# A change to a kernel

A Trainium2 kernel in Tile. Each change is traced through the code before it is run; then its result is given, and at the end why.

## The inputs

From the reference program:

~~~python
D_MODEL = 1024
BATCH = 1
SEQ = 1024
DEPTH = 2
N_MIXERS = 2
HEAD_DIM = 64
MIX_HEADS = 12
MEM_HEADS = 4
MIX_WIDTH = MIX_HEADS * HEAD_DIM
MEM_WIDTH = MEM_HEADS * HEAD_DIM
MEM_TOKENS = 256
MLA_Q_RANK = 384
MLA_KV_RANK = 256
MLA_NOPE_DIM = 64
MLA_ROPE_DIM = 32
MLA_V_DIM = 64
MLA_QK_DIM = MLA_NOPE_DIM + MLA_ROPE_DIM
ROPE_BASE = 10000.0
Q_BLOCK = 128
RWKV_DECAY_RANK = 64
RWKV_A_RANK = 64
RWKV_GATE_RANK = 160
RWKV_GN_EPS = 64e-5
D_FF = 4 * D_MODEL
LN_EPS = 1e-5
RMS_EPS = 1e-6
ALPHA = (2.0 * DEPTH) ** 0.25
BETA = (8.0 * DEPTH) ** -0.25
N_MLA_LAYERS = (DEPTH + 1) // 2
N_RWKV_LAYERS = DEPTH // 2
MLA_IN_COLS = MLA_Q_RANK + MLA_KV_RANK + MLA_ROPE_DIM + MEM_WIDTH
RWKV_TM_COLS = 3 * MIX_WIDTH + RWKV_DECAY_RANK + RWKV_A_RANK + RWKV_GATE_RANK
RWKV_IN_COLS = RWKV_TM_COLS + MEM_WIDTH
kernel_name = "mla_rwkv7_interleaved_deepnorm_memory"
~~~

The reference program's inputs, by name, type and shape:

~~~text
x: float32 [1, 1024, 1024]
mem: float32 [1, 256, 1024]
positions: int32 [1, 1024]
mem_ln_g: float32 [1024]
mem_ln_b: float32 [1024]
w_mem_kv: float32 [1024, 512]
mla_w_in: float32 [1, 1024, 928]
mla_q_norm: float32 [1, 384]
mla_w_q_up: float32 [1, 384, 1152]
mla_kv_norm: float32 [1, 256]
mla_w_kv_up: float32 [1, 256, 1536]
rwkv_w_in: float32 [1, 1024, 2848]
rwkv_mu: float32 [1, 2592]
rwkv_w0: float32 [1, 768]
rwkv_w2: float32 [1, 64, 768]
rwkv_a0: float32 [1, 768]
rwkv_a2: float32 [1, 64, 768]
rwkv_g2: float32 [1, 160, 768]
rwkv_k_k: float32 [1, 768]
rwkv_k_a: float32 [1, 768]
rwkv_r_k: float32 [1, 12, 64]
rwkv_gn_g: float32 [1, 768]
rwkv_gn_b: float32 [1, 768]
w_out: float32 [2, 1024, 1024]
ln1_g: float32 [2, 1024]
ln1_b: float32 [2, 1024]
w_ff1: float32 [2, 1024, 4096]
w_ff2: float32 [2, 4096, 1024]
ln2_g: float32 [2, 1024]
ln2_b: float32 [2, 1024]
~~~

## The kernel

This version passes the check below. Parts that the changes do not touch are left out, as marked.

~~~python
import math
from contextlib import ExitStack
import numpy as np
import concourse.bass as bass
import concourse.tile as tile
from concourse import mybir
from concourse._compat import with_exitstack
F32 = mybir.dt.float32
F32R = mybir.dt.float32r
BF16 = mybir.dt.bfloat16
I32 = mybir.dt.int32
AF = mybir.ActivationFunctionType
ALU = mybir.AluOpType
AX = mybir.AxisListType
PSUM = bass.MemoryType.PSUM
DRAM = bass.MemoryType.DRAM
P = 128
T = 1024
D = 1024
KT = D // P
H = 512
NPAIR = 6
NFF = 4096 // P
NM = 256
CH = 64
# ... lines 26 to 32 left out
_COLS = {}
# ... lines 34 to 51 left out
class Trunk:
    def __init__(self, ctx, tc, a, out):
        self.ctx, self.tc, self.nc, self.a, self.out = ctx, tc, tc.nc, a, out
        nc = self.nc
        pool = lambda name, bufs=1, **k: ctx.enter_context(tc.tile_pool(name=name, bufs=bufs, reuse_waits="tile", **k))
        self.cp = pool("consts")
# ... lines 58 to 61 left out
        self.wr = pool("wraw", 2)
        self.wrs, self.rn = [self.wr], 0
        self.sm = pool("small", 2)
        self.pad(self.sm, 64)
        self.dp = ctx.enter_context(tc.tile_pool(name="scratch", bufs=1, space=DRAM))
        cp = self.cp
# ... lines 68 to 79 left out
        self.Xh, self.Xl = (Halves(*(self.x_tile(part, j) for j in range(2))) for part in "hl")
# ... lines 81 to 83 left out
    def load_split(self, src, shape, pool=None):
        nc = self.nc
        raw = self.raw()
# ... lines 87 to 97 left out
    def split_pair(self, pool=None):
        if pool is None:
            pool = self.wps[self.wn % len(self.wps)]
            self.wn += 1
        return [pool.tile([P, 1024], F32R, name=n, tag=n) for n in ("whi", "wlo")]
    def more_weights(self, stack, name):
        wx = stack.enter_context(self.tc.tile_pool(name=name, bufs=2, reuse_waits="tile"))
        wy = stack.enter_context(self.tc.tile_pool(name=name + "r", bufs=1, reuse_waits="tile"))
        self.wps, self.wrs = [self.wp, wx], [self.wr, self.wr, wy]
# ... lines 107 to 109 left out
    def raw(self):
        self.rn += 1
        return self.wrs[self.rn % len(self.wrs)].tile([P, 1024], F32, name="wraw", tag="wraw")
    def split(self, hi, lo, src):
        h = self.nc.scalar.copy(hi, src)
        l = self.nc.vector.tensor_sub(lo, src, f32(hi))
        return h.ins, l.ins
    def mm3(self, ps, wh, wl, xh, xl, first, last):
        mm = self.nc.tensor.matmul
        mm(ps, wh, xh, start=first, stop=False)
        mm(ps, wh, xl, start=False, stop=False)
        mm(ps, wl, xh, start=False, stop=last)
# ... lines 122 to 130 left out
        for _ in range(3):
# ... lines 132 to 135 left out
    def scale_rows(self, r, g, b, add=None, mul=None):
        (mul or self.nc.gpsimd).tensor_mul(r, r, g)
        (add or self.nc.gpsimd).tensor_add(r, r, b)
# ... lines 139 to 141 left out
    def last_layernorm(self, r, g, b, w, dst):
        nc = self.nc
        y, t = self.row_scale(r)
        A, B = slice(0, 640), slice(640, D)
# ... lines 146 to 165 left out
        for _ in range(3):
# ... lines 167 to 184 left out
        for _ in range(3):
# ... lines 186 to 205 left out
        cs = slice(tt * P, (tt + 2) * P)
# ... lines 207 to 254 left out
        for half in range(2):
# ... lines 256 to 283 left out
        hs = slice(half * H, (half + 1) * H)
# ... lines 285 to 293 left out
        raw = self.raw()[:, cs]
# ... lines 295 to 298 left out
        R, C, S = slice(64, P), slice(64, 96), slice(96, P)
# ... lines 300 to 309 left out
        c1 = 6.28125
# ... lines 311 to 321 left out
    def mla(self):
        nc, a, sm = self.nc, self.a, self.sm
        self.o_d = self.dp.tile([D, T], F32, name="o_d0")
        with ExitStack() as so:
            pool = lambda st, name, bufs=1, **k: st.enter_context(self.tc.tile_pool(name=f"at_{name}", bufs=bufs, reuse_waits="tile", **k))
# ... lines 327 to 335 left out
            with ExitStack() as s:
# ... lines 337 to 364 left out
                    ms = sm.tile([P, 8], F32, name="ms", tag=f"ms{tag}")
# ... lines 366 to 449 left out
                for t in range(KT):
                    ts_ = slice(t * P, (t + 1) * P)
# ... lines 452 to 457 left out
            with ExitStack() as s:
# ... lines 459 to 463 left out
                pst = pool(s, "qpst", 2, space=PSUM)
# ... lines 465 to 467 left out
                for b in range(4):
                    eng = nc.vector if b < 2 else nc.gpsimd
# ... lines 470 to 478 left out
                def project_k(pr):
                    kb = 2 * (pr % 2)
                    wh, wl = self.load_split(kv[:, :, pr * P : (pr + 1) * P], (2, P))
                    for h in range(2):
                        hs = slice(h * H, (h + 1) * H)
# ... lines 484 to 491 left out
                def project_q(pr, h):
                    hs = slice(h * H, (h + 1) * H)
# ... lines 494 to 511 left out
                for u in range(2 * NPAIR):
                    pr, half = u // 2, u % 2
                    qs, kb = nxt, 2 * (pr % 2)
# ... lines 515 to 518 left out
                    for i in range(4 * half, 4 * half + 4):
# ... lines 520 to 523 left out
                        for hds in [(0, 1)] if i < 4 else [(0,), (1,)]:
                            nh = len(hds)
                            w0 = T // nh
# ... lines 527 to 554 left out
                            for g, hd in enumerate(hds):
                                b0 = g * KT // nh
                                for j0 in range(0, i + 1, 4):
                                    jn = min(4, i + 1 - j0)
                                    pt = pst.tile([P, 4, P], F32, name="ps_pt", tag="pt")
# ... lines 560 to 565 left out
                                pts.append(PT[:, b0 : b0 + i + 1, :])
# ... lines 567 to 569 left out
                                nc.tensor.matmul(po[64 * hd : 64 * hd + 64, i4 * P : (i4 + 1) * P], V[:, j, (2 * pr + hd) * 64 : (2 * pr + hd + 1) * 64],
                                                 pts[hd][:, j, :], start=j == 0, stop=j == i)
                        if i4 == 3:
                            (self.put_direct if pr in (0, 1, 2, 5) else put_dram)(pr, i // 4, po)
                for kt in (3, 4, 6, 7):
                    self.fetch_o(kt)
    def rwkv(self, rows_src):
        nc, a, sm = self.nc, self.a, self.sm
        res_src = self.dp.tile([T, D], F32, name="x2_d")
        NC = QT // CH
        self.o_d = self.dp.tile([D, T], F32, name="o_d1")
        lo_d = self.dp.tile([NPAIR, 3 * P, T], F32, name="lo_d")
        q_d = self.dp.tile([P, 2, T], F32, name="q_d")
        rkv_d = self.dp.tile([NPAIR, 3 * P, T], F32, name="rkv_d")
        w_in = a["w_in1"].rearrange("(k p) f -> p k f", p=P)
        with ExitStack() as so:
            pool = lambda st, name, bufs=1, **k: st.enter_context(self.tc.tile_pool(name=f"rw_{name}", bufs=bufs, reuse_waits="tile", **k))
            cp = pool(so, "c")
# ... lines 588 to 590 left out
            psm = pool(so, "psm", 1, space=PSUM)
            psms = [psm]
            self.pad(cp, 256)
            omu = cp.tile([P, 21], F32, name="omu")
            oka = cp.tile([P, 6], F32, name="oka")
            c0 = _COLS["mu"]
            nc.vector.tensor_scalar(omu, self.vec[:, c0 : c0 + 21], -1.0, 1.0, op0=ALU.mult, op1=ALU.add)
            c0 = _COLS["ka"]
            nc.vector.tensor_scalar(oka, self.vec[:, c0 : c0 + 6], -1.0, 1.0, op0=ALU.mult, op1=ALU.add)
            carry = {}
            def in_proj(w, h):
                hs = slice(h * H, (h + 1) * H)
# ... lines 603 to 704 left out
            def fill(n):
                for _ in range(n):
                    if next(pieces, 0) == 0:
                        break
            with ExitStack() as s:
                ip = pool(s, "lora")
                tp = pool(s, "lt", 3)
                psms.append(pool(s, "psm2", 2, space=PSUM))
                psms.append(psms[-1])
                psl = pool(s, "psl", 3, space=PSUM)
                wl = ip.tile([P, 4, 768], F32, name="wl")
                nc.sync.dma_start(wl, a["w_lora"].rearrange("k p f -> p k f"))
                r32 = lambda name, n=T: ip.tile([P, n], F32R, name=name)
                full = lambda name, bufs=1: tp.tile([P, H], F32, name=name, bufs=bufs)
                Ws = [r32(f"ws{i}", 768) for i in range(5)]
                wt = r32("wt", 768)
                Xs_ = {c: (r32(f"{c}h"), r32(f"{c}l")) for c in ("w", "a", "g")}
                Xg = r32("x32")
                af = pool(s, "aff")
                gb = [af.tile([P, D], F32, name=f"aff{i}") for i in range(2)]
                for i in range(2):
                    nc.sync.dma_start(gb[i], a["rows"][2 + i : 3 + i, :].broadcast_to([P, D]))
# ... lines 727 to 733 stand in the diff
                def low_rank():
                    with ExitStack() as st:
                        for ins in self.anchors:
                            st.enter_context(self.tc.issue_after(ins))
                        for i in (0, 1, 3):
                            w = Ws[i]
# ... lines 740 to 746 left out
                        self.split(Ws[2], Ws[4], wl[:, 2, :])
                for h, m in ((h, m) for h in range(2) for m in range(3)):
# ... lines 749 to 752 left out
                    hs = slice(h * H, (h + 1) * H)
# ... lines 754 to 765 left out
                    else:
# ... lines 767 to 769 left out
                        xt = tp.tile([P, H], F32R, name="xt", bufs=1)
                        nc.scalar.copy(Xg[0:64, hs], x2[0:64, :])
                        nc.scalar.copy(xt[64:P, :], x2[64:P, :])
                        nc.vector.tensor_sub(Xg[64:P, hs], x2[64:P, :], f32(xt[64:P, :]))
                for p in range(NPAIR):
                    pc = slice(p * P, (p + 1) * P)
                    for h in range(2):
                        hs = slice(h * H, (h + 1) * H)
                        for j, bias in enumerate(("w0", "a0", None)):
                            ps = psl.tile([P, H], F32, name="ps_l", tag="l")
                            st = tp.tile([P, H], F32, name="l_st", tag="l_st")
                            if bias:
                                xh, xl = Xs_["wa"[j]]
                                nc.tensor.matmul(ps, Ws[j][:, pc], xh[:, hs], start=True, stop=False)
                                nc.tensor.matmul(ps, Ws[j][:, pc], xl[:, hs], start=False, stop=True)
                                nc.scalar.activation(st, ps, AF.Sigmoid, bias=self.col(bias, p))
# ... lines 786 to 797 stand in the diff
                kp = pool(s, "k")
                lp = pool(s, "ld", 2)
                tp = pool(s, "t")
                up = pool(s, "u", 2)
                psg = pool(s, "psg", 2, space=PSUM)
                psi = pool(s, "psi", 2, space=PSUM)
                psq = pool(s, "psq", 1, space=PSUM)
                psx = pool(s, "psx", 1, space=PSUM)
                A, B = slice(0, 64), slice(64, P)
                HD = ((A, 0), (B, 1))
                cm = kp.tile([P, 8, P], F32, name="cm")
                nc.sync.dma_start(cm.rearrange("p a b -> p (a b)"), a["consts"][:, 1664:2688])
                MM, blk, B16 = (cm[:, i, :] for i in (0, 2, 3))
# ... lines 811 to 830 left out
                def prepare(n):
# ... lines 832 to 836 left out
                    d["N"], d["R"] = (up.tile([P, 2, NC, CH], F32, name=c) for c in "NR")
# ... lines 838 to 934 left out
                def invert(n):
                    d = DU[n]
                    U8 = 2 * NC
                    N = d["N"]
# ... lines 939 to 962 left out
                    d["X"] = X = up.tile([P, 2, NC, CH], F32, name="X")
# ... lines 964 to 981 left out
                def sequence(n):
                    d = DU[n]
                    ark, Rm, bkt, W, X, pC = (d[k] for k in ("ark", "R", "bkt", "W", "X", "pC"))
# ... lines 985 to 988 left out
                    yq = psq.tile([P, 2, NC, CH], F32, name="ps_y", tag="y")
                    first = []
# ... lines 991 to 1036 left out
                def finish(n):
                    d = DU.pop(n)
                    pa, gs = d["pa"], d["gs"]
                    y8 = d["yd"].rearrange("p u c i -> p (u c) i")
                    gt = tp.tile([P, 2, QT], F32, name="gt")
                    nc.sync.dma_start(gt, lo_d[pa : pa + 2].rearrange("u (j i) t -> i u j t", i=P)[:, :, 2, gs])
                    mn = sm.tile([P, 8], F32, name="mn")
                    vr = sm.tile([P, 8], F32, name="vr")
                    nc.vector.tensor_reduce(mn, y8, axis=AX.X, op=ALU.add)
                    nc.vector.tensor_scalar(mn, mn, 1.0 / CH, None, op0=ALU.mult)
                    nc.vector.tensor_sub(y8, y8, mn[:, :, None].broadcast_to([P, 8, CH]))
                    ysq = tp.tile([P, 8, CH], F32, name="ysq", tag="o")
                    nc.scalar.activation(ysq, y8, AF.Square)
                    nc.vector.tensor_reduce(vr, ysq, axis=AX.X, op=ALU.add)
                    nc.vector.tensor_scalar(vr, vr, 1.0 / CH, 64e-5, op0=ALU.mult, op1=ALU.add)
                    rs2 = self.rsqrt(vr, 8, "gn")
                    nc.vector.tensor_mul(y8, y8, rs2[:, :, None].broadcast_to([P, 8, CH]))
                    o = tp.tile([P, 2, QT], F32, name="o", tag="o")
                    for u in range(2):
                        po = psx.tile([64, NC, P], F32, name="ps_yo", tag="x")
                        for c in range(NC):
                            nc.tensor.transpose(po[:, c, :], d["yd"][:, u, c, :], self.ident)
                        for R, hd in HD:
                            j = 2 * (pa + u) + hd
                            nc.scalar.activation(c3(o[R, u, :]), po[:, :, R], AF.Identity, scale=self.col("gng", j)[0:64, :], bias=self.col("gnb", j)[0:64, :])
                    nc.gpsimd.tensor_add(o, o, d["bv"])
                    nc.gpsimd.tensor_mul(o, o, gt)
                    nc.sync.dma_start(self.o_d[pa * P : (pa + 2) * P, gs].rearrange("(u i) t -> i u t", i=P), o)
                N = 2 * NPAIR
# ... lines 1066 to 1088 left out
    def out_part(self, psm, R, tt, nh, ks, wo, first):
        nc = self.nc
        ts_, ns = slice(tt * P, (tt + 1) * P), slice(nh * H, (nh + 1) * H)
        ps = psm.tile([P, H], F32, name="ps_o", tag="mm")
# ... lines 1093 to 1098 left out
    def out_row(self, pso, R, tt, ks, wo, first):
        nc = self.nc
        ts_ = slice(tt * P, (tt + 1) * P)
        ps = pso.tile([P, D], F32, name="ps_o", tag="o2")
        for nh in range(2):
            ns = slice(nh * H, (nh + 1) * H)
            for k, (wh, wl) in zip(ks, wo):
                self.mm3(ps[:, ns], self.Xh[:, k, ts_], self.Xl[:, k, ts_], wh[:, ns], wl[:, ns], k == ks[0], k == ks[-1])
        if first:
# ... lines 1108 to 1110 left out
    def out_and_ff(self, layer, res_src, res_dst, last, R=None):
        nc, a = self.nc, self.a
        n_d = self.dp.tile([T, D], F32, name=f"n_d{layer}")
        h_d = self.dp.tile([7 * NFF // 2 * P, H], F32, name=f"h_d{layer}")
        h_rows = lambda k, p, n=1: h_d[(k * NFF // 2 + p) * P : (k * NFF // 2 + p + n) * P, :]
        A11_, A12_, A22_, S1_, S2_, S3_, S4_ = range(7)
        pool_of = lambda st: lambda name, bufs=1, **k: st.enter_context(self.tc.tile_pool(name=f"{name}{layer}", bufs=bufs, reuse_waits="tile", **k))
        wv = a["w_ff1"][layer].rearrange("(k p) f -> p k f", p=P)
        quad = lambda t: t.rearrange("p (a b) -> p a b", b=P)
# ... lines 1120 to 1126 stand in the diff
            def slot_pair():
                return slot(), slot()
            np_ = s1 = None
            with ExitStack() as s1:
                pool = pool_of(s1)
                np_ = pool("nw")
                tp = pool("tb")
                new = lambda i, dt=F32R: np_.tile([P, 4, T], dt, name=f"N{i}", tag=f"N{i}")
                TB = [tp.tile([P, 4, 1024], F32R, name=f"TB{i}") for i in range(2)]
                blk = lambda t: t.rearrange("p a (b c) -> p (a b) c", c=H)
# ... lines 1137 to 1143 stand in the diff
                    for k in range(4):
                        for i, (x, y) in enumerate(((0, 0), (0, 1), (1, 0))):
                            yield nc.tensor.matmul(ps, A[x][:, k, :], B[y][:, k, :], start=fresh and k == 0 and i == 0,
                                                   stop=k == 3 and i == 2, skip_group_check=True)
# ... lines 1148 to 1165 stand in the diff
                    def norm(tt):
                        self.normalise2(rows_of(tt))
                        nc.sync.dma_start(n_d[tt * P : (tt + 2) * P, :].rearrange("(t p) d -> p t d", p=P), rows_of(tt))
                    def first_half(tt):
                        cs, es, i = span(tt)
                        norm(tt)
                        for q, K in enumerate((K0, K1)):
                            self.columns(rows_of(tt), q, pst, B0[q][i], 2 * layer)
# ... lines 1174 to 1180 stand in the diff
                        split(T3, es, t)
# ... lines 1182 to 1191 stand in the diff
                        region = new
                        for tt in range(KT):
                            nc.sync.dma_start(R[:, tt, :], res_src[tt * P : (tt + 1) * P, :])
                        wo = []
                        for k in range(8):
                            to = (TB[k // 2][:, 2 * (k % 2), :], TB[k // 2][:, 2 * (k % 2) + 1, :]) if k < 4 else slot_pair() if k < 6 else self.split_pair()
                            wo.append(self.load_into(a["w_out"][layer, k * P : (k + 1) * P, :], *to))
# ... lines 1199 to 1208 left out
                    else:
                        K1 = new(0), new(1)
                        region = lambda i: self.x_tile("hl"[i], 1)
                        part, wo = [(6, 0), (7, 1), (4, 2), (5, 3)], self.wo
                        for k, _ in part[2:]:
                            wo.append(self.load_into(a["w_out"][layer, k * P : (k + 1) * P, :], *slot_pair()))
                        for tt in range(KT):
                            if tt == 6:
                                self.fetch_o(4, 2, slice(QT * 3, T))
                                self.fetch_o(5, 3, slice(QT * 3, T))
                            self.out_row(pso, R, tt, range(4), wo, False)
                            if tt % 2:
                                (first_half if tt < 4 else norm)(tt - 1)
                            if tt == 3:
                                ahead(0)
                                ahead(1)
                    s4.close()
# ... lines 1226 to 1237 stand in the diff
                            nc.scalar.copy(c, A)
                            yield from products(B, we[p]["A12"], B21, True)
                            nc.vector.tensor_add(c, c, B)
                            As.append(A)
                            todo.append(p)
                    stream = early()
                    def fill(*counts):
                        def between(g):
# ... lines 1246 to 1296 stand in the diff
                    nc.vector.scalar_tensor_tensor(t, t, 0.0, t, op0=ALU.max, op1=ALU.mult)
                def relu2_act(t, src=None):
                    nc.scalar.activation(t, t if src is None else src, AF.Relu)
                    nc.scalar.activation(t, t, AF.Square)
                def first(p, w):
                    A, B = bank(psB, "ps_f"), bank(psB, "ps_f2")
                    product(A, w["A11"], B11, True)
                    cq.append(slot(F32))
                    c = cq[p][:, 0:H]
                    nc.scalar.copy(c, A)
                    product(B, w["A12"], B21, True)
                    nc.vector.tensor_add(c, c, B)
                    relu2_act(c)
                    store(A11_, p, c)
# ... lines 1311 to 1323 left out
                def final(p, w, A, u, C):
                    c, q = cq[p][:, 0:H], cq[p][:, H:]
                    product(A, w["S4"], B22, False)
                    k, v = buffer(), buffer()
                    relu2_act(k, A)
                    product(C, w["A22"], T4, False)
                    nc.vector.tensor_add(u, u, C)
                    relu2(u)
                    store(A12_, p, u)
                    nc.vector.tensor_add(q, k, q)
                    store(S1_, p, q)
                    nc.vector.tensor_sub(k, c, k)
                    store(S3_, p, k)
                    nc.vector.tensor_sub(c, q, c)
                    store(S2_, p, c)
                    nc.vector.tensor_sub(v, u, c)
                    store(S4_, p, v)
                for p in todo:
                    relu2(cq[p][:, 0:H])
# ... lines 1343 to 1349 stand in the diff
                    m = middle(p, w, A)
                    if held and p < EARLY:
# ... lines 1352 to 1378 stand in the diff
                t = slot(F32)
                nc.sync.dma_start(t, a["rows"][i + j : i + j + 1, :].broadcast_to([P, D]))
# ... lines 1381 to 1524 stand in the diff
        self.split(hi, lo, raw)
        return hi, lo
def pack(inputs):
    f = lambda n: np.ascontiguousarray(inputs[n])
    colz = lambda v, n: np.ascontiguousarray(v.reshape(n, P).T)
    x = f("x")[0]
    vec = np.zeros((P, NCOL), np.float32)
    def put(name, m):
        vec[:, _COLS[name] : _COLS[name] + m.shape[1]] = m
# ... lines 1534 to 1536 left out
    wr = f("rwkv_w_in")[0]
    z96 = lambda m: np.concatenate([m, np.zeros(m.shape[:-1] + (96,), np.float32)], axis=-1)
    cut = lambda m: [m[..., 2304:2432], m[..., 2432:2560], z96(m[..., 2560:2592])]
    rkv = lambda m: [m[..., j * 768 + p * P : j * 768 + (p + 1) * P] for p in range(NPAIR) for j in range(3)]
    w_in1 = np.concatenate(cut(wr) + [wr[:, 2592:2848]] + rkv(wr), axis=-1)
# ... lines 1542 to 1589 left out
    rows = np.stack([f("ln1_g")[0], f("ln1_b")[0], f("ln2_g")[0], f("ln2_b")[0],
# ... lines 1591 to 1607 left out
def kernel(**inputs):
# ... lines 1609 to 1613 left out
    for name, v in packed.items():
        v = np.ascontiguousarray(v)
        arrays[f"in_{name}_dram"] = v
        args.append(nc.dram_tensor(f"in_{name}_dram", v.shape, mybir.dt.from_np(v.dtype), kind="ExternalInput").ap())
    args.append(nc.dram_tensor("out_0_dram", (T, D), F32, kind="ExternalOutput").ap())
# ... lines 1619 to 1622 left out
~~~

## The check

Each version is built for the chip and then run in the instruction-level simulator with its race detector on. The run must end, and the outputs must be finite and agree with the reference within bounds. A version can fail by a data race, a semaphore race, a deadlock, NaN or inf, wrong values, a read of memory that it has not written, or a refusal by the build. The simulator fills memory that was never written with NaN and refuses most reads of bytes that still belong to an earlier tile. Tile gives a tile its slot at its first write; tiles of one tag take their slots in the order in which the code first writes them, while other ready work may be reordered; a deadlock over slots is found when the kernel is built.

## Change 1, to the kernel above

~~~diff
--- before.py
+++ after.py
@@ -727,7 +727,7 @@
                 def affine(t):
                     x = af.tile([P, D], F32, name="affx", tag="affx", bufs=2)
                     nc.sync.dma_start(x, rows_src[t * P : (t + 1) * P, :])
-                    self.scale_rows(x, *gb)
+                    self.scale_rows(x, *gb, nc.vector, nc.vector)
                     nc.sync.dma_start(res_src[t * P : (t + 1) * P, :], x)
                 ws = {}
                 wx = pool(s, "wx", side="right")
@@ -786,12 +786,12 @@
                             else:
                                 xh, xl = Xs_["g"]
                                 self.mm3(ps, Ws[2][:, pc], Ws[4][:, pc], xh[:, hs], xl[:, hs], True, False)
-                                nc.tensor.matmul(ps, Ws[3][:, pc], Xg[:, hs], start=False, stop=True)
+                                m_l = nc.tensor.matmul(ps, Ws[3][:, pc], Xg[:, hs], start=False, stop=True).ins
                                 nc.vector.tensor_copy(st, ps)
                             nc.sync.dma_start(lo_d[p][j * P : (j + 1) * P, hs], st)
-                    affine(p)
-                for t in (6, 7):
-                    affine(t)
+                    if p < 4:
+                        with self.tc.issue_after(m_l):
+                            affine(4 + p)
                 fill(12)
                 psms[:] = [psm]
             with ExitStack() as s:
@@ -1120,7 +1120,7 @@
         T0, T1 = slice(0, H), slice(H, T)
         with ExitStack() as s:
             pool = pool_of(s)
-            cps = [pool("cp", 2)]
+            cp = pool("cp").tile([P, 2, H], F32, name="cpair")
             pst = pool("pstr", 2, space=PSUM, side="right")
             slp = pool("sl", 4)
             slot = lambda dt=F32R: slp.tile([P, 1024], dt, name="slot", tag="slot")
@@ -1137,7 +1137,7 @@
                 T2, T3 = ([blk(TB[i][:, 2 * j : 2 * j + 2, :]) for i in range(2)] for j in range(2))
                 K0 = self.Xh.t[0], self.Xl.t[0]
                 psA = pool_of(s1)("psA", 2, space=PSUM, side="right")
-                SR, we, EARLY = [], [], 4
+                SR, we, cq, EARLY = [], [], [], 4
                 pin = self.tc.keep_in_program_order
                 bank = lambda p, name: p.tile([P, H], F32, name=name, tag="mm")
                 def products(ps, A, B, fresh):
@@ -1148,18 +1148,54 @@
                 def ahead(p):
                     if not SR:
                         SR.append(region(0))
-                    raw = self.wr.tile([P, 1024], F32, name="wraw", tag="wraw")
+                    cq.append(slot(F32))
+                    raw = cq[p] if p >= 2 else self.wr.tile([P, 1024], F32, name="wraw", tag="wraw")
                     nc.sync.dma_start(quad(raw), wv[:, :, 2 * P * p : 2 * P * p + P])
                     z = SR[0][:, 2 * (p % 2), :], SR[0][:, 2 * (p % 2) + 1, :]
                     self.split(*z, raw)
                     we.append({"A11": [quad(t[:, 0:H]) for t in z], "A12": [quad(t[:, H:]) for t in z]})
+                rawp = pool("traw1")
+                eb = []
+                def blocks(p, pool=None):
+                    raw, w = [], {}
+                    for j in range(2):
+                        t = pool.tile([P, 1024], F32, name="wraw", tag="wraw") if pool else self.raw()
+                        t = t.rearrange("p (k f) -> p k f", k=4)
+                        nc.sync.dma_start(t, wv[:, 4 * j : 4 * j + 4, 2 * P * p : 2 * P * (p + 1)])
+                        raw.append(t)
+                    (a11, a21), (a12, a22) = ((t[:, :, 0:P], t[:, :, P:]) for t in raw)
+                    if p >= EARLY:
+                        wa = slot()
+                        w["A11"] = quad(wa[:, 0:H]), quad(wa[:, H:])
+                        self.split(*w["A11"], a11)
+                    if p >= EARLY:
+                        wb = [t.rearrange("p (k f) -> p k f", k=4) for t in self.split_pair()]
+                        w["A12"], w["A22"] = ([t[:, :, c] for t in wb] for c in (slice(0, P), slice(P, 2 * P)))
+                        self.split(wb[0], wb[1], raw[1])
+                    else:
+                        if p % 2 == 0:
+                            eb.append(self.split_pair())
+                        w["A22"] = [quad(t[:, p % 2 * H : (p % 2 + 1) * H]) for t in eb[-1]]
+                        self.split(*w["A22"], a22)
+                    eng = nc.vector
+                    eng.tensor_add(a22, a21, a22)
+                    eng.tensor_sub(a21, a11, a21)
+                    eng.tensor_sub(a11, a22, a11)
+                    eng.tensor_sub(a12, a12, a11)
+                    z = SR[(p + 1) % 2]
+                    flat = lambda t: t.rearrange("p k f -> p (k f)")
+                    for j in range(2):
+                        self.split(z[:, 2 * j, :], z[:, 2 * j + 1, :], flat(raw[j]))
+                    half = lambda j, i: [z[:, 2 * j + x, :].rearrange("p (k f) -> p k f", k=4)[:, :, i * P : (i + 1) * P] for x in range(2)]
+                    w.update(S1=half(1, 1), S2=half(0, 0), S3=half(0, 1), S4=half(1, 0))
+                    return w
                 with ExitStack() as s2:
-                    xq = pool_of(s2)("xq", 4, side="right")
+                    xq = pool_of(s2)("xq", side="right")
                     s3 = s2.enter_context(ExitStack())
-                    rawp = pool_of(s3)("traw")
+                    rawp0 = pool_of(s3)("traw0")
                     s4 = s2.enter_context(ExitStack())
                     pso = pool_of(s4)("pso", 2, space=PSUM)
-                    B0 = [[rawp.tile([P, 4, 2 * P], F32, name=f"tr{q}{i}") for i in range(2)] for q in range(2)]
+                    B0 = [[p.tile([P, 4, 2 * P], F32, name=f"tr{q}{i}") for i in range(2)] for q, p in enumerate((rawp0, rawp))]
                     split = lambda Z, c, t: self.split(Z[0][:, :, c], Z[1][:, :, c], t)
                     span = lambda tt: (slice(tt * P, (tt + 2) * P), slice(tt % 4 * P, (tt % 4 + 2) * P), tt // 2 % 2)
                     rows_of = lambda tt: R.t[tt // 4][:, tt % 4 : tt % 4 + 2, :]
@@ -1174,7 +1210,7 @@
                             split(K, cs, B0[q][i])
                     def second_half(tt, between):
                         cs, es, i = span(tt)
-                        x0, x1, t = (xq.tile([P, 4, 2 * P], F32, name="xT", tag="xq") for _ in range(3))
+                        x0, x1, t = (xq.tile([P, 4, 2 * P], F32, name=n, tag=n, bufs=b) for n, b in (("x0", 2), ("x1", 1), ("xt", 1)))
                         for q, x in enumerate((x0, x1)):
                             self.columns(rows_of(tt), q, pst, x, 2 * layer, pin, between)
                         nc.vector.tensor_sub(t, x1, x0)
@@ -1182,10 +1218,13 @@
                         nc.vector.tensor_sub(x0, x0, B0[0][i])
                         nc.vector.tensor_sub(t, x1, x0)
                         split(T2, es, t)
+                        def rest():
+                            split(K1, cs, x1)
+                            nc.vector.tensor_sub(B0[1][i], B0[1][i], t)
+                        if tt == 4:
+                            rest()
                         split(K0, cs, x0)
-                        split(K1, cs, x1)
-                        nc.vector.tensor_sub(t, B0[1][i], t)
-                        return es, t
+                        return rest
                     if R is None:
                         K1 = self.Xh.t[1], self.Xl.t[1]
                         R = Halves(new(0, F32), new(1, F32))
@@ -1226,12 +1265,11 @@
                     psB = pool_of(s1)("psB", 4, space=PSUM)
                     cut = lambda t, c: (t[0][:, :, c], t[1][:, :, c])
                     B11, TA, B21, B22 = cut(K0, T0), cut(K0, T1), cut(K1, T0), cut(K1, T1)
-                    As, cq, todo = [], [], []
+                    As, todo = [], []
                     def early():
                         for p in range(EARLY):
                             if p >= 2:
                                 ahead(p)
-                            cq.append(slot(F32))
                             c = cq[p][:, 0:H]
                             A, B = bank(psB, "ps_f"), bank(psA, "ps_f2")
                             yield from products(A, we[p]["A11"], B11, True)
@@ -1246,51 +1284,25 @@
                             for _, m in zip(range(counts[g]), stream):
                                 pin(m)
                         return between
-                    late = [second_half(4, fill(0, 6, 6, 16)), second_half(6, fill(0, 6, 6, 99))]
+                    second_half(4, fill(0, 6, 6, 16))
+                    rest = second_half(6, fill(0, 6, 6, 99))
+                    SR.append(region(1))
+                    w0 = blocks(0, self.wr)
+                    rest()
                     s3.close()
-                    t4p = pool_of(s1)("t4")
-                    T4 = [blk(t4p.tile([P, 2, 1024], F32R, name=f"T4{i}")) for i in range(2)]
-                    for es, t in late:
-                        split(T4, es, t)
-                cps += [pool_of(s)("cq", 4, side="right")] * 2
-                wr2 = pool_of(s)("wr2", 2, side="right")
-                self.wrs = [self.wr, wr2]
-                SR.append(region(1))
-                def blocks(p):
-                    raw, w = [], {}
-                    for j in range(2):
-                        t = self.raw().rearrange("p (k f) -> p k f", k=4)
-                        nc.sync.dma_start(t, wv[:, 4 * j : 4 * j + 4, 2 * P * p : 2 * P * (p + 1)])
-                        raw.append(t)
-                    (a11, a21), (a12, a22) = ((t[:, :, 0:P], t[:, :, P:]) for t in raw)
-                    if p >= EARLY:
-                        wa = slot()
-                        w["A11"] = quad(wa[:, 0:H]), quad(wa[:, H:])
-                        self.split(*w["A11"], a11)
-                    wb = [t.rearrange("p (k f) -> p k f", k=4) for t in self.split_pair()]
-                    w["A12"], w["A22"] = ([t[:, :, c] for t in wb] for c in (slice(0, P), slice(P, 2 * P)))
-                    if p >= EARLY:
-                        self.split(wb[0], wb[1], raw[1])
-                    else:
-                        self.split(*w["A22"], a22)
-                    eng = nc.vector if p < 2 else nc.gpsimd
-                    eng.tensor_add(a22, a21, a22)
-                    eng.tensor_sub(a21, a11, a21)
-                    eng.tensor_sub(a11, a22, a11)
-                    eng.tensor_sub(a12, a12, a11)
-                    z = SR[(p + 1) % 2]
-                    flat = lambda t: t.rearrange("p k f -> p (k f)")
-                    for j in range(2):
-                        self.split(z[:, 2 * j, :], z[:, 2 * j + 1, :], flat(raw[j]))
-                    half = lambda j, i: [z[:, 2 * j + x, :].rearrange("p (k f) -> p k f", k=4)[:, :, i * P : (i + 1) * P] for x in range(2)]
-                    w.update(S1=half(1, 1), S2=half(0, 0), S3=half(0, 1), S4=half(1, 0))
-                    return w
+                    wr2 = pool("wr2", 2)
+                    self.wrs = [self.wr, wr2]
+                t4p = pool("t4", side="right")
+                T4 = [blk(t4p.tile([P, 2, 1024], F32R, name=f"T4{i}")) for i in range(2)]
+                for i in range(2):
+                    split(T4, slice(2 * i * P, 2 * (i + 1) * P), B0[1][i])
+                cring = [cp[:, i, :] for i in range(2)] + [B0[1][i].rearrange("p a b -> p (a b)")[:, j * H : (j + 1) * H] for i in range(2) for j in range(2)]
                 def product(ps, A, B, fresh):
                     for _ in products(ps, A, B, fresh):
                         pass
                 def buffer():
-                    cps.append(cps.pop(0))
-                    return cps[-1].tile([P, H], F32, name="c", tag="c")
+                    cring.append(cring.pop(0))
+                    return cring[-1]
                 def store(k, p, t):
                     nc.sync.dma_start(h_rows(k, p), t)
                 def relu2(t):
@@ -1343,7 +1355,7 @@
                     store(A11_, p, cq[p][:, 0:H])
                 held = None
                 for p in range(NFF // 2):
-                    w = blocks(p)
+                    w = blocks(p) if p else w0
                     A = As[p] if p < EARLY else first(p, w)
                     if held and p >= EARLY:
                         final(*held)
@@ -1352,27 +1364,31 @@
                         final(*held)
                     held = (p, w, A) + m
                 final(*held)
-            self.second_product(layer, res_dst, last, n_d, h_rows, s, pool_of, pst, slot, wr2)
+            self.second_product(layer, res_dst, last, n_d, h_rows, s, pool_of, pst, slot)
             self.wrs = [self.wr]
-    def second_product(self, layer, res_dst, last, n_d, h_rows, s, pool_of, pst, slot, wr2):
+    def second_product(self, layer, res_dst, last, n_d, h_rows, s, pool_of, pst, slot):
         nc, a = self.nc, self.a
         A11_, A12_, A22_, S1_, S2_, S3_, S4_ = range(7)
         pool = pool_of(s)
         N = NFF // 2
         wv = a["w_ff2"][layer].rearrange("(n i p) d -> i p n d", i=2, p=P)
         self.new_x()
-        hs_ = [t[:, i : i + 2, :] for t in self.Xh.t + self.Xl.t for i in (0, 2)]
+        parts = self.Xh.t + self.Xl.t
+        c0, c1 = slice(0, H), slice(H, D)
+        two = lambda t, n=2: t[:, : n * H].rearrange("p (n t) -> p n t", n=n)
+        full = [[two(t[:, i + j, :]) for j in range(2)] for t in parts for i in (0, 2)]
         R = pool("res").tile([P, KT, D], F32, name="R")
-        B_ = pool("dk").tile([P, N, H], F32, name="dk")
+        sd, sw, sy = ExitStack(), ExitStack(), ExitStack()
+        kb = pool("dkb").tile([P, N // 2, H], F32, name="dkb")
+        ka = pool_of(sd)("dka").tile([P, N // 2, H], F32, name="dka")
+        D_ = lambda p, n: (ka if p < N // 2 else kb)[:, p % (N // 2) : p % (N // 2) + n, :]
         psx = pool("psx", 2, space=PSUM)
-        X = [p.tile([P, H], F32, name="ps_y", tag=t) for p, t in ((pst, "tr"), (pst, "tr"), (psx, "x"), (psx, "x"))]
-        sy, sw = ExitStack(), ExitStack()
+        X = [p.tile([P, H], F32, name="ps_y", tag=t) for p, t in ((psx, "x"), (psx, "x"), (pst, "tr"), (pst, "tr"))]
         psy, psz = pool_of(sy)("psy", 2, space=PSUM), pool_of(sy)("psz", 2, space=PSUM, side="right")
         Y = [p.tile([P, H], F32, name="ps_z", tag="y") for p in (psy, psy, psz, psz)]
-        w3 = pool_of(sw)("w3", 4)
-        self.wrs = [self.wr, wr2]
-        c0, c1 = slice(0, H), slice(H, D)
-        two = lambda t, n: t[:, : n * H].rearrange("p (n t) -> p n t", n=n)
+        w3, w4 = pool_of(sw)("w3", 2), pool_of(sw)("w4", 2)
+        w5 = pool("w5", 4, side="right")
+        self.wrs, self.rn = [self.wr, w4], 1
         def rows(i):
             out = []
             for j in range(2):
@@ -1381,144 +1397,141 @@
                 out.append(t)
             return out
         def hidden(k, p, n=2):
-            t = self.raw()
-            nc.sync.dma_start(two(t, n), h_rows(k, p, n).rearrange("(n p) t -> p n t", p=P))
+            t = two(self.raw(), n)
+            nc.sync.dma_start(t, h_rows(k, p, n).rearrange("(n p) t -> p n t", p=P))
             return t
-        def weight(i, j, p, n=2):
-            t = self.raw()
-            nc.sync.dma_start(two(t, n), wv[i][:, p : p + n, j * H : (j + 1) * H])
+        def weight(i, j, p, n=2, t=None):
+            t = two(self.raw(), n) if t is None else t
+            nc.sync.dma_start(t, wv[i][:, p : p + n, j * H : (j + 1) * H])
             return t
-        on = [0]
-        def home():
-            on[0] += 1
-            z = hs_[on[0] % 8]
-            return z[:, 0, :], z[:, 1, :]
-        def operand(t, z=None):
-            z = z or home()
+        def ring(homes):
+            while True:
+                yield from homes
+        def operand(t, home):
+            z = [x[:, : t.shape[1], :] for x in home]
             self.split(*z, t)
             return z
         def block(ps, t, ops, fresh, end):
             last_ = len(ops) - 1
-            for i, (A, B, n) in enumerate(ops):
+            for i, (A, B) in enumerate(ops):
+                n = A[0].shape[1]
                 for u in range(n):
-                    ts_, cs = slice(u * H + t * P, u * H + (t + 1) * P), slice(u * H, (u + 1) * H)
                     for j, (x, y) in enumerate(((0, 0), (0, 1), (1, 0))):
-                        nc.tensor.matmul(ps[t], A[x][:, ts_], B[y][:, cs], start=fresh and i == u == j == 0,
-                                         stop=end and i == last_ and u == n - 1 and j == 2, skip_group_check=True)
-        def product(ps, A, B, n, fresh, end):
-            for t in range(4):
-                block(ps, t, [(A, B, n)], fresh, end)
+                        m = nc.tensor.matmul(ps[t], A[x][:, u, t * P : (t + 1) * P], B[y][:, u, :], start=fresh and i == u == j == 0,
+                                             stop=end and i == last_ and u == n - 1 and j == 2, skip_group_check=True)
+            return m.ins
+        def product(ps, A, B, fresh, end):
+            return [block(ps, t, [(A, B)], fresh, end) for t in range(4)]
         def out(ps, t, tt, cs, fresh):
             r = R[:, tt, cs]
             if fresh:
                 nc.vector.scalar_tensor_tensor(r, r, ALPHA, ps[t], op0=ALU.mult, op1=ALU.add)
             else:
                 nc.vector.tensor_add(r, r, ps[t])
-        steps = [(p, 2) for p in range(0, N, 2)]
-        first = [(0, 1), (1, 1)] + steps[1:]
-        for i, (p, n) in enumerate(first):
-            fresh, end = i == 0, i == len(first) - 1
+        steps = range(0, N, 2)
+        home = ring(full)
+        for i, (p, n) in enumerate([(0, 1), (1, 1)] + [(p, 2) for p in steps[1:]]):
+            fresh, end = i == 0, p == steps[-1]
             if n == 1:
-                t = self.raw()
+                t = two(self.raw())
                 for j, k in enumerate((A11_, A12_)):
-                    nc.sync.dma_start(t[:, j * H : (j + 1) * H], h_rows(k, p))
-                w = self.raw()
-                nc.sync.dma_start(two(w, 2), a["w_ff2"][layer, 2 * p * P : 2 * (p + 1) * P, c0].rearrange("(i p) d -> p i d", p=P))
-                za = operand(t, (slot(), slot()) if i == 0 else None)
-                zb = operand(w, self.split_pair())
-                A1, A2 = ([x[:, c] for x in za] for c in (c0, c1))
-                B1, B2 = ([x[:, c] for x in zb] for c in (c0, c1))
-                nc.vector.tensor_sub(B_[:, p, :], w[:, c1], w[:, c0])
+                    nc.sync.dma_start(t[:, j, :], h_rows(k, p))
+                w = two(self.raw())
+                nc.sync.dma_start(w, a["w_ff2"][layer, 2 * p * P : 2 * (p + 1) * P, c0].rearrange("(i p) d -> p i d", p=P))
+                za = operand(t, [two(slot()) for _ in range(2)] if i == 0 else next(home))
+                zb = operand(w, [two(x) for x in self.split_pair()])
+                (A1, B1), (A2, B2) = ([[x[:, j : j + 1, :] for x in z] for z in (za, zb)] for j in range(2))
             else:
-                ta, tb = hidden(A11_, p), weight(0, 0, p)
-                A1, B1 = operand(ta), operand(tb)
-                tc_, td = hidden(A12_, p), weight(1, 0, p)
-                A2, B2 = operand(tc_), operand(td)
-                nc.vector.tensor_sub(B_[:, p : p + 2, :], two(td, 2), two(tb, 2))
-            product(X, A1, B1, n, fresh, end)
+                A1, B1 = operand(hidden(A11_, p), next(home)), operand(weight(0, 0, p), next(home))
+                A2, B2 = operand(hidden(A12_, p), next(home)), operand(weight(1, 0, p, t=D_(p, 2)), next(home))
+            ms = product(X, A1, B1, fresh, end)
             if end:
                 for t in range(4):
                     out(X, t, t, c0, True)
-            product(Y, A2, B2, n, fresh, end)
+            product(Y, A2, B2, fresh, end)
             if i == 0:
-                g1, b1 = rows(4 * layer)
-                self.wrs = [self.wr, wr2, w3, w3]
+                with self.tc.issue_after(ms[0]):
+                    g1, b1 = rows(4 * layer)
+                self.wrs = [self.wr, w4, w3, w5, w5]
             else:
                 r = R[:, i - 1, :]
-                nc.sync.dma_start(r, n_d[(i - 1) * P : i * P, :])
-                self.scale_rows(r, g1, b1, nc.vector, nc.vector)
+                with self.tc.issue_after(ms[0]):
+                    if i == 1:
+                        weight(1, 0, 0, t=D_(0, 2))
+                    nc.sync.dma_start(r, n_d[(i - 1) * P : i * P, :])
+                    self.scale_rows(r, g1, b1, nc.vector, nc.vector)
         for t in range(4):
             out(Y, t, t, c0, False)
-        for i, (p, n) in enumerate(steps):
-            end = i == len(steps) - 1
+        home = ring(full)
+        for p in steps:
+            end = p == steps[-1]
             t11, t12, t22 = weight(0, 0, p), weight(0, 1, p), weight(1, 1, p)
             nc.vector.tensor_sub(t11, t12, t11)
             nc.vector.tensor_sub(t22, t22, t11)
-            A, B = operand(hidden(S2_, p)), operand(t22)
-            A2, B2 = operand(hidden(S1_, p)), operand(t11)
-            product(X, A, B, n, False, end)
+            A, B = operand(hidden(S2_, p), next(home)), operand(t22, next(home))
+            A2, B2 = operand(hidden(S1_, p), next(home)), operand(t11, next(home))
+            nc.vector.tensor_sub(D_(p, 2), D_(p, 2), t22)
+            product(X, A, B, False, end)
             if end:
                 for t in range(4):
                     out(X, t, t, c1, True)
-            product(Y, A2, B2, n, i == 0, end)
+            product(Y, A2, B2, p == 0, end)
         for t in range(4):
             out(Y, t, 4 + t, c1, True)
-        for i, (p, n) in enumerate(steps):
-            end = i == len(steps) - 1
-            t12, t22 = weight(0, 1, p), weight(1, 1, p)
-            nc.vector.tensor_sub(t12, t22, t12)
-            A, B = operand(hidden(S3_, p)), operand(t12)
-            A2, B2 = operand(hidden(S4_, p)), operand(t22)
-            d = B_[:, p : p + 2, :]
-            nc.vector.tensor_sub(d, d, two(t12, 2))
-            product(X, A, B, n, False, end)
-            if end:
-                for t in range(4):
-                    out(X, t, 4 + t, c1, False)
-            product(Y, A2, B2, n, False, end)
+        for p in steps:
+            product(Y, operand(hidden(S4_, p), next(home)), operand(weight(1, 1, p), next(home)), False, p == steps[-1])
         for t in range(4):
             out(Y, t, t, c1, False)
         sy.close()
-        sw.close()
-        self.wrs = [self.wr, wr2]
-        pst = pool("pstr2", 2, space=PSUM)
-        if last:
-            g2, b2 = rows(2 + 4 * layer)
-            homes = [home() for _ in hs_]
-            groups = [[q] for q in steps[:4]] + [steps[4:]]
-        else:
-            op = pool("op", 2)
-            pair = lambda: [x[:, i, :] for x in [op.tile([P, 2, 1024], F32R, name="op", tag="op")] for i in range(2)]
-            homes = [self.split_pair(), self.split_pair(), (slot(), slot()), (slot(), slot()), pair(), pair()]
-            groups = [[q] for q in steps[:5]] + [steps[5:]]
-        m = 0
+        pst = pool("pstr2", 2, space=PSUM, side="right")
+        g2, b2 = rows(2 + 4 * layer)
+        def affine(tt):
+            self.scale_rows(R[:, tt, :], g2, b2, nc.vector, nc.vector)
+            nc.sync.dma_start(res_dst[tt * P : (tt + 1) * P, :], R[:, tt, :])
         def finish(tt):
             if last and tt == KT - 1:
                 self.last_layernorm(R[:, tt, :], g2, b2, self.raw(), res_dst[tt * P : (tt + 1) * P, :])
             elif last:
                 self.normalise(R[:, tt, :])
-                self.scale_rows(R[:, tt, :], g2, b2, nc.vector if tt >= 6 else None)
-                nc.sync.dma_start(res_dst[tt * P : (tt + 1) * P, :], R[:, tt, :])
+                affine(tt)
             elif tt % 2:
                 r = R[:, tt - 1 : tt + 1, :]
                 self.normalise2(r)
                 self.to_T(r, tt - 1, pst, 1)
-                nc.sync.dma_start(res_dst[(tt - 1) * P : (tt + 1) * P, :].rearrange("(t p) d -> p t d", p=P), r)
-        for i, g in enumerate(groups):
-            end = i == len(groups) - 1
-            ops = []
-            for p, n in g:
-                A = operand(hidden(A22_, p), homes[m % len(homes)])
-                B = operand(B_[:, p : p + 2, :].rearrange("p n t -> p (n t)"), homes[(m + 1) % len(homes)])
-                m += 2
-                ops.append((A, B, n))
-            for t in range(4):
-                block(X, t, ops, False, end)
-                if end:
-                    out(X, t, 4 + t, c0, True)
-                    finish(4 + t)
-            if not end and i < 4:
-                finish(i)
+                if tt >= 4:
+                    nc.sync.dma_start(res_dst[(tt - 1) * P : (tt + 1) * P, :].rearrange("(t p) d -> p t d", p=P), r)
+        if not last:
+            home = ring([[t[:, 2 * j : 2 * j + 2, T // 2 :] for j in range(2)] for t in parts])
+        for i, p in enumerate(steps):
+            t12, t22 = weight(0, 1, p), weight(1, 1, p)
+            nc.vector.tensor_sub(t12, t22, t12)
+            product(X, operand(hidden(S3_, p), next(home)), operand(t12, next(home)), False, p == steps[-1])
+            if 1 <= i < 5:
+                finish(i - 1)
+        for t in range(4):
+            out(X, t, 4 + t, c1, False)
+        k = 4 if last else 6
+        ops = []
+        for i, p in enumerate(steps):
+            if i == 4 and not last:
+                sw.close()
+                sd.close()
+                self.wrs = [self.wr, w5, w5]
+                op = pool("op", 4)
+            z = [next(home) if i < k or last else [op.tile([P, 2, H], F32R, name=n, tag=n) for n in ("oph", "opl")] for _ in range(2)]
+            A, B = operand(hidden(A22_, p), z[0]), operand(D_(p, 2), z[1])
+            if i < k:
+                product(X, A, B, False, False)
+                if not last and 1 <= i < 5:
+                    affine(i - 1)
+            else:
+                ops.append((A, B))
+        for t in range(4):
+            block(X, t, ops, False, True)
+            out(X, t, 4 + t, c0, True)
+            finish(4 + t)
+        sw.close()
+        sd.close()
     def load_into(self, src, hi, lo):
         raw = self.raw()
         self.nc.sync.dma_start(raw, src)
~~~

### Trace

1. The hunks, in order.
- 727: the rwkv `affine` moves to VectorE; it reads `rows_src` and writes `res_src`.
- 786: `affine` now runs for t = 4..7 only, under `issue_after(m_l)`.
- 1120: pool `cp` becomes one tile [P,2,H].
- 1137: `cq` is declared earlier.
- 1148: `ahead` takes a `slot`, used as raw staging for p ≥ 2; `blocks` moves up and uses `eb`; `B0` is split over `traw0` and `traw1`.
- 1174: `xq` gets tags x0 (2 bufs), x1 (1), xt (1).
- 1182: `rest()` writes in place into `B0[1][i]`.
- 1226: `cq.append` leaves `early`.
- 1246: `blocks(0)` runs early; `wr2` and `t4` move; `cring` replaces `cps`.
- 1343: `w0` serves p = 0.
- 1352: `dk` becomes `ka`/`kb`; pools w3, w4, w5; `X` banks swap order.
- 1381: home rings, `D_`, separate S4 and S3 loops, pool `op`, a new `affine`.

2. Tag `slot`, 4 bufs. Can it deadlock? `cq[0]` and `cq[1]` get slots at `nc.scalar.copy(c, A)`, after the `slot_pair()` weights are consumed by `out_row`. `cq[2]` and `cq[3]` are first written by their DMA: `wv[:, :, 2Pp : 2Pp+P]` is 8×128 = 1024 columns, the whole tile. `self.split(*z, raw)` reads it before the copy overwrites columns 0:512. At p = 4, `wa = slot()` comes after `final` of p = 0..2, so three slots are free. No cycle forms.

3. `rest()`. For tt = 4, i = 0 and es = 0:256; for tt = 6, i = 1 and es = 256:512. `split(T4, slice(2*i*P, 2*(i+1)*P), B0[1][i])` gives the same ranges. At tt = 4 `rest()` runs at once, so the single-buffered x1 and xt are released before tt = 6 writes them. `B0[1]` sits in `traw1` on s1 and outlives `s3.close()`. T4 receives the old values.

4. `blocks(0, self.wr)`. It takes two `wraw` tiles from a pool of 2. `z = SR[1]`; in the `R is None` branch this is tag N1, the second half of R, whose last read is `columns` inside `second_half(6)`, traced earlier. `eb[0]` holds A22 of p = 0 in columns 0:512 and p = 1 in 512:1024; `quad` gives [P,4,128], matching `a22`. All operands of the VectorE adds are SBUF from partition 0.

5. SBUF in the first product. Old peak: cp 4 + traw 16 + xq 16 KiB. New: cp 4 + traw1 8 + traw0 8 + xq 4×4 KiB; then wr2 (8) replaces traw0 and t4 (16) replaces xq. The peak stays at 36 KiB.

6. `cring` has six views. `final` takes two (`k`, `v`). For p < 4 the order is u(p−1), k, v, u(p), k, v if `middle` takes one, which is exactly six before u(p−1) returns. `middle` is left out, so its count is not decided here.

7. Algebra of the second product. X = A11·B11 and Y = A12·B21 go to rows 0..3, c0. X += S2·T2 with T2 = B22 − (B12 − B11) goes fresh to rows 0..3, c1. Y = S1·T1 goes fresh to rows 4..7, c1; Y += S4·B22 is added to rows 0..3, c1; X += S3·(B22 − B12) is added to rows 4..7, c1. `D_` is loaded with B21: `D_(0, 2)` at i = 1, and p = 2..14 through `t=D_(p, 2)`. Then `tensor_sub(D_, D_, t22)` gives B21 − T2, equal to the old B21 − B11 − (B22 − B12). The first loop has 9 trips, loading R rows 0..7 at i = 1..8. The sums agree.

8. Homes. `full` has 8 homes, at most 4 per step. For `not last`, the ring becomes 4 homes in columns 512:1024, while `finish(1)` and `finish(3)` call `to_T` for row tiles 0..3; `to_T` is left out, and those tokens are columns 0:512 under the `Xh[:, k, ts_]` indexing. Steps i = 6, 7 use 4 `oph` and 4 `opl` tiles against bufs = 4, so `finish(5)` and `finish(7)` do not overwrite held operands. For `last`, i = 4..7 hold 8 distinct homes.

9. Space and banks. Old SBUF: res 32 + dk 32 + w3 16 + cq 8 + wr2 8 = 96 KiB. New: 32 + 16 + 16 + 8 + 8 + 16 = 96 KiB. At i = 4, `op` needs 8×4 = 32 KiB, and closing w3, w4 and dka frees 32; `ka` (p < 8) was last read at i = 3. PSUM: pstr, psx, psy, psz take 8 banks, and pstr2 follows `sy.close()`. Both fit as before.

10. Raw ring. `[wr, w4, w3, w5, w5]` offers two buffers per entry, and the heaviest step takes five raws. For `not last`, after i = 4 only wr and w5 are drawn, both still open.

11. Row tiles 0..3 between the layers. In layer 0 the new `affine(i - 1)`, i = 1..4, scales them with `rows(2)` and stores them by `nc.sync.dma_start(res_dst[tt * P : (tt + 1) * P, :], R[:, tt, :])`. Row tiles 4..7 go to `res_dst` unscaled under `if tt >= 4`. In rwkv, `res_src = self.dp.tile([T, D], F32, name="x2_d")` is a tile created inside that function, after layer 0 is traced, and the diff leaves the line alone. So `res_dst` of layer 0 cannot be `x2_d`. Who writes `x2_d`? Only `nc.sync.dma_start(res_src[t * P : (t + 1) * P, :], x)`. Old: t = 0..5 in the loop, then 6 and 7. New: p = 0 gives t = 4, p = 3 gives t = 7, p = 4 and 5 give nothing. Rows 0:512 of `x2_d` have lost their writer, and their scaled values lie in the other tensor.

12. The read. The lines that consume `res_src` are left out. The diff does not alter them, and the passing code filled all eight row tiles as the residual of layer 1. The `scratch` pool lives on `ctx`, so these bytes belong to no earlier tile; they hold the simulator's NaN fill. The residual of tokens 0..511 then carries NaN into layer 1's normalisation and the feed-forward products.

13. Weighing. Steps 2 to 5 and 7 to 10 close on printed lines, with no build refusal or deadlock found. The `cring` depth in step 6 is only a possible wrong-value fault and would not stop the run. The missing writer of `x2_d` rows 0:512 is certain on every schedule. The forecast is NaN on the way and in the output, with a report as an unwritten read as the second possibility.

Verdict before the run: it produces NaN or inf (chance of passing: 6 in 100).

### Result

The version produced NaN or inf.

~~~text
NonfiniteError: x2_d_9785 has 131072 nan elements, 100%
~~~

## Trying a fix

Steps 11 and 12 found this. `x2_d` is `res_src` in `rwkv`, and 131072 is 128 × 1024, one whole row tile, read at 100% NaN. Only `affine(4 + p)` for `p < 4` writes there, so row tiles 0..3 need their already scaled rows brought over from `rows_src`.

~~~diff
--- before.py
+++ after.py
@@ -793,4 +793,5 @@
                         with self.tc.issue_after(m_l):
                             affine(4 + p)
+                        nc.sync.dma_start(res_src[p * P : (p + 1) * P, :], rows_src[p * P : (p + 1) * P, :])
                 fill(12)
                 psms[:] = [psm]
~~~

For p = 0..3 the copy fills row tiles 0..3 and `affine(4 + p)` fills 4..7, so all eight have a writer and none is scaled twice. The copy takes no SBUF slot. It rests on `rows_src` being layer 0's `res_dst`, which is likely from the old `affine`. A wrong value further on, which the NaN hid, is the main remaining risk; `middle` and `to_T` are not printed. Chance of passing: 86 in 100.

The patched version passed the check.

The run confirms that the row tile copies give the residual its missing rows, with values within bounds; the patched version was not run on a chip. The patch cures the fault and orders nothing needlessly. Its cost is four DRAM-to-DRAM copies, so row tiles 0..3 are still stored a second time in `rwkv`. That `rows_src` is layer 0's `res_dst` was inferred from a left-out call; the pass supports it.

## Why change 1 failed

The rule comes from the check: memory that was never written holds NaN, so each row that a reader loads from a DRAM tile needs a writer of that same tile; equal rows stored in another tensor do not count. Before the change the loop over `NPAIR` with `affine(p)`, followed by `for t in (6, 7)`, gave all eight row tiles such a writer. A chip would be harmed as well (not run): the code gives it no write of those rows, so tokens 0..511 would take stale HBM bytes as their residual.

The trace in hindsight. Step 11 decided it, and its count of the rows that `affine(4 + p)` covers holds. The forecast in steps 12 and 13 that the NaN would reach layer 1's normalisation and the output did not hold: the message names `x2_d`, so the run stopped at the NaN there and nothing further on was reached.

Steps 6 and 8 rested on the left-out `middle` and `to_T`, so the sentence in step 13 that steps 7 to 10 close on printed lines is false for step 8. The patched version keeps the six-view `cring`, the half-column homes and the pool sizes of steps 5 and 9; those doubts are settled for the build and the simulator, not for the chip.

To carry over. When a change drops, shortens or moves the stores that fill a tile, list the rows that each remaining store covers and check that every row a later reader loads has a writer of that same tile.
